# A change to a kernel

A Trainium2 kernel in Tile for eight cores. Each change is traced through the code before it is run; then its result is given, and at the end why.

## The inputs

From the reference program:

~~~python
D_MODEL = 2048
BATCH = 1
SEQ = 512
DEPTH = 1
CHUNK = 64
N_META = 16
D_RWKV = 1024
RWKV_HEAD = 64
N_RWKV_HEADS = D_RWKV // RWKV_HEAD
D_DECAY_LORA = 64
D_AAA_LORA = 64
D_CONV = 1024
CONV_GROUP = 64
CONV_WIDTH = 3
RMS_EPS = 1e-6
LNX_EPS = 64e-5
RW_COLS = 4 * D_RWKV + D_DECAY_LORA + D_AAA_LORA
CV_COLS = 4 * D_CONV
IN_COLS = RW_COLS + CV_COLS
D_MIX = D_RWKV + D_CONV
kernel_name = "hymba_rwkv7_shortconv_block"
_drawn_inputs = setup_float32
def setup_float32(seed: int = 0) -> dict:
    key = jax.random.key(0)
    ks = jax.random.split(key, 20)
    f32 = jnp.float32
    x = jax.random.normal(ks[0], (BATCH, SEQ, D_MODEL), f32)
    meta_tokens = jax.random.normal(ks[1], (N_META, D_MODEL), f32)
    norm_in_g = 1.0 + 0.05 * jax.random.normal(ks[2], (DEPTH, D_MODEL), f32)
    w_in = jax.random.normal(ks[3], (DEPTH, D_MODEL, IN_COLS), f32) * D_MODEL ** -0.5
    mu_shift = jax.random.uniform(ks[4], (DEPTH, RW_COLS), f32)
    w0 = jax.random.uniform(ks[5], (DEPTH, D_RWKV), f32, minval=-6.0, maxval=1.0)
    w_lora_up = jax.random.normal(ks[6], (DEPTH, D_DECAY_LORA, D_RWKV), f32) * D_DECAY_LORA ** -0.5
    a0 = 0.1 * jax.random.normal(ks[7], (DEPTH, D_RWKV), f32)
    a_lora_up = jax.random.normal(ks[8], (DEPTH, D_AAA_LORA, D_RWKV), f32) * D_AAA_LORA ** -0.5
    k_k = 0.85 + 0.05 * jax.random.normal(ks[9], (DEPTH, D_RWKV), f32)
    k_a = 1.0 + 0.05 * jax.random.normal(ks[10], (DEPTH, D_RWKV), f32)
    r_k = 0.1 * jax.random.normal(ks[11], (DEPTH, N_RWKV_HEADS, RWKV_HEAD), f32)
    lnx_g = 1.0 + 0.05 * jax.random.normal(ks[12], (DEPTH, D_RWKV), f32)
    lnx_b = 0.01 * jax.random.normal(ks[13], (DEPTH, D_RWKV), f32)
    conv_w = jax.random.normal(ks[14], (DEPTH, CONV_WIDTH, D_CONV), f32) * CONV_WIDTH ** -0.5
    w_out = jax.random.normal(ks[15], (DEPTH, D_MIX, D_MODEL), f32) * D_MIX ** -0.5
    norm_f_g = 1.0 + 0.05 * jax.random.normal(ks[16], (D_MODEL,), f32)
    return {"x": x, "meta_tokens": meta_tokens, "norm_in_g": norm_in_g, "w_in": w_in,
            "mu_shift": mu_shift, "w0": w0, "w_lora_up": w_lora_up, "a0": a0,
            "a_lora_up": a_lora_up, "k_k": k_k, "k_a": k_a, "r_k": r_k,
            "lnx_g": lnx_g, "lnx_b": lnx_b, "conv_w": conv_w, "w_out": w_out,
            "norm_f_g": norm_f_g}
def setup_float32(seed=0):
    import zlib
    import numpy as np
    out = dict(_drawn_inputs(seed))
    spreads = {}
    factors = {'w_lora_up': 3.754,
     'a0': 5.063,
     'k_k': 12.272,
     'k_a': 3.761,
     'lnx_g': 3.981,
     'lnx_b': 28.445}
    for name, (base, spread) in spreads.items():
        noise = np.random.default_rng([zlib.crc32(name.encode()), seed]).standard_normal(out[name].shape)
        drawn = base * np.exp(spread * noise) if base else spread * noise
        out[name] = __import__('jax').numpy.asarray(drawn.astype(out[name].dtype))
    for name, factor in factors.items():
        out[name] = (out[name] * factor).astype(out[name].dtype)
    return out
def setup_inputs():
    return {k: jnp.asarray(v).astype(jnp.bfloat16) for k, v in setup_float32(0).items()}
~~~

## The kernel

This version passes the check below.

~~~python
import numpy as np
import ml_dtypes
from concourse import mybir
import concourse.bass as bass
from concourse.libnrt import PhysicalAddress, get_dma_mask_from_physical
SH = ("core_a", "core_b", "hbm")
GROUPS = [list(range(8))]
BF = mybir.dt.bfloat16
F32 = mybir.dt.float32
AF = mybir.ActivationFunctionType
ALU = mybir.AluOpType
L, NM, D = 528, 16, 2048
HL = 264
def input_shard_spec():
    return {
        "w0": (None, SH), "a0": (None, SH), "k_k": (None, SH), "k_a": (None, SH),
        "r_k": (None, SH, None), "lnx_g": (None, SH), "lnx_b": (None, SH),
        "conv_w": (None, None, SH), "w_lora_up": (None, None, SH), "a_lora_up": (None, None, SH),
        "w_out": (None, None, SH), "norm_f_g": (SH,),
    }
def _consts():
    c = {}
    i64 = np.zeros((128, 64)); cen = np.zeros((128, 64)); mn = np.zeros((128, 128)); mb = np.zeros((128, 64)); mi = np.zeros((128, 64))
    t = np.arange(64)
    for h in range(2):
        for s in range(64):
            p = 64 * h + s
            i64[p, s] = 1
            cen[p, :] = -1.0 / 64
            cen[p, s] += 1
            mn[p, :64] = -1.0 * (t < s); mn[p, 64:] = -1.0 * (s < t)
            mb[p] = s < t
            mi[p] = s <= t
    c["i64"] = i64; c["cen"] = cen; c["mn"] = mn; c["mb"] = mb; c["mi"] = mi
    bo = np.zeros((128, 128)); bo[:64, :64] = 1; bo[64:, 64:] = 1
    c["bones"] = bo; c["bmean"] = bo / 64
    off, cur = {}, 0
    for k, v in c.items():
        off[k] = (cur, v.shape[1]); cur += v.shape[1]
    return np.concatenate(list(c.values()), 1), off
def _select():
    s = np.zeros((8, 82, 66 + 32))
    for r in range(8):
        for t in range(66):
            s[r, t if (r or t >= 16) else 66 + t, t] = 1
        s[r, :32, 66:] = np.eye(32)
    return s.reshape(8 * 82, 98)
def _peer(arm, r):
    node_base = arm.logical - arm.logical % 8
    for q in range(8):
        pa = PhysicalAddress.from_phys(arm.pa.host_device_id * 8 + q, node_id=arm.node_id_4)
        if pa.to_logical() == node_base + r:
            return pa
def kernel(tc, ins, outs):
    nc = tc.nc
    V, S, P, T = nc.vector, nc.scalar, nc.gpsimd, nc.tensor
    pid = nc.partition_id()
    out = outs[0]
    x, meta, w_in = ins["x"][0], ins["meta_tokens"], ins["w_in"][0]
    cst, off = _consts()
    cdram = nc.inline_tensor(cst.astype(ml_dtypes.bfloat16), name="cst_tab")
    sdram = nc.inline_tensor(_select().astype(ml_dtypes.bfloat16), name="sel_tab")
    from contextlib import ExitStack
    with ExitStack() as es:
        sb = es.enter_context(tc.sbuf_pool(name="sb", bufs=1))
        wk = es.enter_context(tc.sbuf_pool(name="wk", bufs=2))
        pp = es.enter_context(tc.psum_pool(name="pp", bufs=2))
        pr = es.enter_context(tc.psum_pool(name="pr", bufs=1))
        def tl(name, shape, dt=BF):
            return sb.tile(shape, dt, name=name)
        def pslot(name, shape, dt=F32):
            return pp.tile(shape, dt, name=name, tag="pp")
        xm = tl("xm", [82, D])
        sel = tl("sel", [82, 98])
        prg = tl("prg", [16, 128])
        prow = tl("prow", [16, 128])
        ct = tl("ct", [128, cst.shape[1]])
        C = {k: ct[:, o:o + n] for k, (o, n) in off.items()}
        dma = nc.sync.dma_start
        dma(out=xm[16:66, :], in_=x[bass.ds(pid * 66, 50), :])
        before = nc.s_assert_within(pid * 66 - ((pid + 7) >> 3) * 16, 0, 446, skip_runtime_bounds_check_because="66 r - 16 for r in 1..7, 0 for r = 0")
        dma(out=xm[0:16, :], in_=x[bass.ds(before, 16), :])
        dma(out=xm[66:82, :], in_=meta[:, :])
        dma(out=sel[:], in_=sdram[bass.ds(pid * 82, 82), :])
        dma(out=prg[:], in_=ins["norm_in_g"][0].rearrange("(k c) -> k c", c=128))
        wv = w_in.rearrange("(k p) c -> p k c", p=128)
        order = ["lo", "k", "v", "r", "g", "hc", "Cg", "gc", "Bg"]
        colbase = {"r": 0, "k": 1024, "v": 2048, "g": 3072, "Bg": 4224, "Cg": 5248, "hc": 6272, "gc": 7296}
        wt = {}
        def loadw(j):
            wt[j] = wk.tile([128, 16, 128], BF, name=f"w_{j}", tag="w", bufs=5)
            dma(out=wt[j][:], in_=wv[:, :, 4096:4224] if j == "lo" else wv[:, :, bass.ds(pid * 128 + colbase[j], 128)])
        loadw("lo")
        dma(out=ct[:], in_=cdram[:, :])
        V.memset(prow[:], 0.0)
        dma(out=prow[4:5, :], in_=ins["mu_shift"][:, 4096:4224])
        for j, nm in enumerate(["w0", "a0"]):
            dma(out=prow[5 + j:6 + j, :], in_=ins[nm][:, :])
        lup = tl("lup", [128, 128])
        dma(out=lup[0:64, :], in_=ins["w_lora_up"][0])
        loadw("k")
        dma(out=lup[64:128, :], in_=ins["a_lora_up"][0])
        dma(out=prow[0:4, :], in_=ins["mu_shift"][0, 0:4096].rearrange("(j c) -> j c", j=4)[:, bass.ds(pid * 128, 128)])
        for j, nm in enumerate(["k_k", "k_a"]):
            dma(out=prow[7 + j:8 + j, :], in_=ins[nm][:, :])
        dma(out=prow[9:10, :], in_=ins["r_k"][:].rearrange("a h n -> a (h n)"))
        dma(out=prow[10:11, :], in_=ins["lnx_g"][:, :])
        loadw("v")
        dma(out=prow[11:12, :], in_=ins["lnx_b"][:, :])
        dma(out=prow[12:15, :], in_=ins["conv_w"][0])
        for j in order[3:]:
            loadw(j)
        wo = tl("wo", [128, 16, 256])
        dma(out=wo[:], in_=ins["w_out"][0].rearrange("(k p) c -> p k c", p=128))
        xres = tl("xres", [128, 4, 256])
        dma(out=xres[:], in_=x.rearrange("(i p) c -> p i c", p=128)[:, :, bass.ds(pid * 256, 256)])
        gf = tl("gf", [128, 256])
        dma(out=gf[:], in_=ins["norm_f_g"][:].unsqueeze(0).to_broadcast([128, 256]))
        mine = tl("mine", [128, 16, 66])
        agh = [tl(f"agh{j}", [128, 8, 4, 66]) for j in range(4)]
        zsb = tl("zsb", [128, 66]); agz = tl("agz", [128, 8, 66])
        mix, ag = {}, {}
        MK = [("c", 0), ("c", 1), ("r", 0), ("r", 1)]
        for b, hf in MK:
            mix[b, hf] = tl(f"mix{b}{hf}", [128, 256])
            ag[b, hf] = tl(f"ag{b}{hf}", [128, 8, 256])
        gb = tl("gb", [128, 4, 8, 258], mybir.dt.uint16)
        gbB, gbF = gb[:].bitcast(BF), gb[:].bitcast(F32)
        cc = es.enter_context(tc.collective(replica_groups=GROUPS, sems=13,
                                            shared_outs=[t[:] for t in agh] + [agz[:]] + [ag[k][:] for k in MK] + [gb[:]]))
        sem = dict(zip(["h0", "h1", "h2", "h3", "z"] + MK + [0, 1, 2, 3], cc.sems))
        def gather(key, dst, src):
            inc = cc.remote_dma_broadcast_einops(dst, src, remote_sem=sem[key], repeat="R p f -> S p R f")
            cc.wait_inc(sem[key], inc, acquire=[dst])
        epsb = tl("epsb", [128, 3], F32)
        V.memset(epsb[:, 0:1], 1e-6)
        V.memset(epsb[:, 1:2], 64e-5)
        V.memset(epsb[:, 2:3], 12.0 * float(np.log(2.0)))
        eps_in, eps_ln, b_kk = epsb[:, 0:1], epsb[:, 1:2], epsb[:, 2:3]
        dum = tl("dum", [128, 1], F32)
        S.activation(dum[:], epsb[:, 0:1], AF.Ln)
        smask = tl("smask", [128, L])
        P.memset(smask[:], 1.0)
        P.memset(smask[:, 0:1], 0.0)
        P.memset(smask[:, 16:L:64], 0.0)
        P.memset(gbF, 0.0)
        ss = tl("ss", [82, 2], F32)
        junk = tl("junk", [128, 2, 1024])
        S.activation(junk[0:82, 0], xm[:, 0:1024], AF.Square, accum_out=ss[:, 0:1])
        V.scalar_tensor_tensor(junk[0:82, 1], in0=xm[:, 1024:2048], scalar=1.0, in1=xm[:, 1024:2048], op0=ALU.mult, op1=ALU.mult, accum_out=ss[:, 1:2])
        sbias = tl("sbias", [82, 1], F32)
        V.tensor_scalar(sbias[:], ss[:, 1:2], 1.0 / D, 1e-6, op0=ALU.mult, op1=ALU.add)
        rs = tl("rs", [82, 1], F32)
        S.activation(rs[:], ss[:, 0:1], AF.Ln, scale=1.0 / D, bias=sbias[:])
        S.activation(rs[:], rs[:], AF.Exp, scale=-0.5)
        dh = tl("dh", [82, 66]); dl = tl("dl", [82, 66])
        V.tensor_scalar(dh[:], sel[:, 0:66], rs[:], None, op0=ALU.mult)
        V.scalar_tensor_tensor(dl[:], in0=sel[:, 0:66], scalar=rs[:], in1=dh[:], op0=ALU.mult, op1=ALU.subtract)
        psg = pslot("psg", [128, 16], BF)
        T.transpose(psg[:], prg[:], sel[0:16, 66:82])
        gin = tl("gin", [128, 16], F32)
        V.tensor_copy(gin[:], psg[:])
        for j in range(4):
            pt = pr.tile([128, 4, 66], F32, name="xp", tag=["a1", "b1", "a2", "b2"][j])
            for kk in range(4):
                k = 4 * j + kk
                T.matmul(pt[:, kk], lhsT=xm[:, 128 * k:128 * k + 128], rhs=dh[:], start=True, stop=False)
                T.matmul(pt[:, kk], lhsT=xm[:, 128 * k:128 * k + 128], rhs=dl[:], start=False, stop=True)
            if j != 1:
                V.tensor_tensor(mine[:, 4 * j:4 * j + 4], in0=pt[:], in1=gin[:, 4 * j:4 * j + 4].unsqueeze(2).to_broadcast([128, 4, 66]), op=ALU.mult)
            else:
                for kk in range(4):
                    S.activation(mine[:, 4 * j + kk], pt[:, kk], AF.Copy, scale=gin[:, 4 * j + kk:4 * j + kk + 1])
            gather(f"h{j}", agh[j][:].rearrange("p r k t -> p r (k t)"), mine[:, 4 * j:4 * j + 4].rearrange("p k t -> p (k t)"))
        pz = pslot("pz", [128, 66])
        for k in range(16):
            T.matmul(pz[:], lhsT=wt["lo"][:, k, :], rhs=mine[:, k], start=k == 0, stop=k == 15)
        S.activation(zsb[:], pz[:], AF.Copy)
        gather("z", agz[:], zsb[:])
        agzf = agz[:].rearrange("p r t -> p (r t)")
        prm = tl("prm", [128, 16], F32)
        pst = pslot("pst", [128, 16], BF)
        T.transpose(pst[:], prow[:], sel[0:16, 66:82])
        V.tensor_copy(prm[:], pst[:])
        col = lambda j: prm[:, j:j + 1]
        mu1 = tl("mu1", [128, 5], F32)
        V.tensor_scalar(mu1[:], prm[:, 0:5], -1.0, 1.0, op0=ALU.mult, op1=ALU.add)
        hw = tl("hw", [128, 4], F32)
        V.tensor_scalar(hw[:], prm[:, 5:9], 0.5, None, op0=ALU.mult)
        ka1 = tl("ka1", [128, 1], F32)
        V.tensor_scalar(ka1[:], prm[:, 8:9], -0.5, 1.0, op0=ALU.mult, op1=ALU.add)
        cwh = tl("cwh", [128, 3], F32)
        V.tensor_scalar(cwh[:], prm[:, 12:15], 0.5, None, op0=ALU.mult)
        h2 = lambda ap: ap.rearrange("p (a b) -> p a b", a=2)
        def proj(j):
            ps = pslot("psp", [128, 2, 512])
            for k in range(16):
                for a in range(2):
                    T.matmul(ps[:, a, 0:HL].rearrange("p (r t) -> p r t", r=4), lhsT=wt[j][:, k, :], rhs=agh[k // 4][:, 4 * a:4 * a + 4, k % 4, :],
                             start=k == 0, stop=k == 15)
            return ps[:, :, 0:HL]
        def shift(j, src, mi):
            t1 = wk.tile([128, L + 2], BF, name="t1")
            V.memset(t1[:, 0:1], 0.0)
            S.activation(h2(t1[:, 1:L + 1]), src, AF.Copy, scale=col(mi))
            o = tl(f"p_{j}", [128, L])
            V.scalar_tensor_tensor(h2(o[:]), in0=src, scalar=mu1[:, mi:mi + 1], in1=h2(t1[:, 0:L]), op0=ALU.mult, op1=ALU.add)
            return o
        lo = shift("lo", h2(agzf), 4)
        tw = tl("tw", [64, L])
        S.activation(tw[:], lo[0:64, :], AF.Tanh)
        def up(rows, src):
            ps = pslot("psp", [128, 2, 512])
            for a in range(2):
                T.matmul(ps[:, a, 0:HL], lhsT=lup[rows, :], rhs=src[:, a * HL:(a + 1) * HL], start=True, stop=True)
            return ps[:, :, 0:HL]
        zw = up(slice(0, 64), tw[:])
        th = tl("th", [128, L], F32)
        S.activation(h2(th[:]), zw, AF.Tanh, scale=0.5, bias=hw[:, 0:1])
        za = up(slice(64, 128), lo[64:128, :])
        tha = tl("tha", [128, L])
        S.activation(h2(tha[:]), za, AF.Tanh, scale=0.5, bias=hw[:, 1:2])
        c5 = float(0.5 * np.exp(-0.5))
        lw = tl("lw", [128, L], F32)
        V.tensor_scalar(lw[:], th[:], -c5, -c5, op0=ALU.mult, op1=ALU.add)
        cum = tl("cum", [128, L], F32)
        V.tensor_tensor_scan(cum[:], smask[:], lw[:], 0.0, op0=ALU.mult, op1=ALU.add)
        Pb = tl("Pb", [128, L + 2])
        V.memset(Pb[:, 0:1], 1.0)
        S.activation(Pb[:, 1:L + 1], cum[:], AF.Exp)
        Pn = tl("Pn", [128, L])
        S.activation(Pn[:], cum[:], AF.Exp, scale=-1.0)
        PC = tl("PC", [128, 9], F32)
        S.activation(PC[:], cum[:, 15:L:64], AF.Exp)
        kPe = tl("kPe", [128, L])
        V.tensor_scalar(kPe[:], Pb[:, 0:L], col(7), None, op0=ALU.mult)
        V.tensor_copy(kPe[:, 16:L:64], col(7).to_broadcast([128, 8]))
        aa = tl("aa", [128, L]); fk = tl("fk", [128, L]); kaP = tl("kaP", [128, L]); fkP = tl("fkP", [128, L])
        V.tensor_scalar(aa[:], tha[:], 0.5, 0.5, op0=ALU.mult, op1=ALU.add)
        V.scalar_tensor_tensor(kaP[:], in0=aa[:], scalar=col(7), in1=Pn[:], op0=ALU.mult, op1=ALU.mult)
        V.tensor_scalar(fk[:], tha[:], hw[:, 3:4], ka1[:], op0=ALU.mult, op1=ALU.add)
        V.tensor_tensor(fkP[:], in0=fk[:], in1=Pn[:], op=ALU.mult)
        kt = shift("k", proj("k"), 1)
        sq = tl("sq", [128, L])
        S.activation(sq[:], kt[:], AF.Square, scale=col(7))
        n2 = pslot("n2", [128, 2, 512])
        for a in range(2):
            T.matmul(n2[:, a, 0:HL], lhsT=C["bones"], rhs=sq[:, a * HL:(a + 1) * HL], start=True, stop=True)
        n2s = tl("n2s", [128, L], F32)
        V.tensor_scalar(h2(n2s[:]), n2[:, :, 0:HL], 1e-24, None, op0=ALU.max)
        S.activation(n2s[:], n2s[:], AF.Ln, scale=float(2.0 ** 24))
        ri = tl("ri", [128, L])
        S.activation(ri[:], n2s[:], AF.Exp, scale=-0.5, bias=b_kk)
        kr = tl("kr", [128, L])
        V.tensor_tensor(kr[:], in0=kt[:], in1=ri[:], op=ALU.mult)
        al = tl("al", [128, L]); be = tl("be", [128, L]); ka = tl("ka", [128, L])
        V.tensor_tensor(al[:], in0=kr[:], in1=kPe[:], op=ALU.mult)
        V.tensor_tensor(be[:], in0=kr[:], in1=kaP[:], op=ALU.mult)
        V.tensor_tensor(ka[:], in0=kt[:], in1=fkP[:], op=ALU.mult)
        hs = lambda h, n: slice(64 * h, 64 * h + n)
        class Grp:
            def __init__(g, gi, t0, n, c, tags):
                g.gi, g.t0, g.n, g.c, g.tags = gi, t0, n, c, tags
                g.ci = {0: 0, 1: 1, 2: 5}[gi]
                g.steps = 3 if gi == 2 else n
                g.rows = [hs(0, c), hs(1, c)] if c < 64 else [slice(0, 128)]
            def t(g, q):
                return slice(g.t0 + q * g.c, g.t0 + (q + 1) * g.c)
            def ps(g, nm, shape, w):
                return pr.tile(shape, F32, name=nm, tag=g.tags[w])
            def sbt(g, nm, shape, bufs=1):
                return wk.tile(shape, BF, name=f"{nm}_{g.gi}", bufs=bufs)
            def each(g, fn):
                for q in range(g.n):
                    for h in range(2):
                        fn(q, hs(h, g.c), hs(h, 64))
            def inverse(g):
                n, c = g.n, g.c
                pN = g.ps("pN", [128, 2, n, c], 0)
                def f(q, o, ch):
                    T.matmul(pN[o, 0, q], lhsT=al[ch, g.t(q)], rhs=be[ch, g.t(q)], start=True, stop=True)
                    T.matmul(pN[o, 1, q], lhsT=be[ch, g.t(q)], rhs=al[ch, g.t(q)], start=True, stop=True)
                g.each(f)
                PQ = g.sbt("PQ", [128, 2, n, c], 2)
                mn = C["mn"].rearrange("p (a b) -> p a b", a=2)
                for rw in g.rows:
                    m = rw.stop - rw.start
                    V.tensor_tensor(PQ[rw], in0=pN[rw], in1=mn[rw, :, 0:c].unsqueeze(2).to_broadcast([m, 2, n, c]), op=ALU.mult)
                yield
                pB = g.ps("pB", [128, n, c], 1)
                g.each(lambda q, o, ch: T.matmul(pB[o, q], lhsT=ka[ch, g.t(q)], rhs=al[ch, g.t(q)], start=True, stop=True))
                g.B3 = g.sbt("B3", [128, n, c])
                R = g.sbt("R", [128, n, c], 2)
                for rw in g.rows:
                    m = rw.stop - rw.start
                    V.tensor_tensor(R[rw], in0=PQ[rw, 1], in1=C["i64"][rw, 0:c].unsqueeze(1).to_broadcast([m, n, c]), op=ALU.add)
                    V.tensor_tensor(g.B3[rw], in0=pB[rw], in1=C["mb"][rw, 0:c].unsqueeze(1).to_broadcast([m, n, c]), op=ALU.mult)
                g.tr = g.sbt("tr", [128, 4, n, 64])
                p4 = pslot("p4", [128, 3, n, 64] if n == 4 else [128, 3, n, 64])
                for w, src in enumerate([al, be, ka]):
                    g.each(lambda q, o, ch: T.matmul(p4[o, w, q], lhsT=src[ch, g.t(q)], rhs=C["i64"][ch, :], start=True, stop=True))
                for rw in g.rows:
                    S.activation(g.tr[rw, 0:3], p4[rw], AF.Copy)
                yield
                m_ = 2
                while m_ < c:
                    kk = 2 if 2 * m_ < c else 1
                    pn = g.ps("pn", [128, 2, n, c], 0)
                    def f(q, o, ch):
                        T.matmul(pn[o, 0, q], lhsT=PQ[o, 1, q], rhs=PQ[o, 0, q], start=True, stop=True)
                        if kk == 2:
                            T.matmul(pn[o, 1, q], lhsT=PQ[o, 0, q], rhs=PQ[o, 1, q], start=True, stop=True)
                    g.each(f)
                    PQ = g.sbt("PQ", [128, 2, n, c], 2)
                    for rw in g.rows:
                        S.activation(PQ[rw, 0:kk], pn[rw, 0:kk], AF.Copy)
                    pR = g.ps("pR", [128, n, c], 1)
                    g.each(lambda q, o, ch: T.matmul(pR[o, q], lhsT=PQ[o, 0, q], rhs=R[o, q], start=True, stop=True))
                    Rn = g.sbt("R", [128, n, c], 2)
                    for rw in g.rows:
                        V.tensor_tensor(Rn[rw], in0=pR[rw], in1=R[rw], op=ALU.add)
                    R = Rn
                    m_ *= 2
                    yield
                g.R = R
            def values(g):
                n, c = g.n, g.c
                pv = pslot("pv", [128, 2, 512])
                tv = pv[:, 0, 0:n * 64].rearrange("p (a b) -> p a b", a=n)
                lv = pv[:, 1, 0:n * 64].rearrange("p (a b) -> p a b", a=n)
                g.each(lambda q, o, ch: T.matmul(tv[o, q], lhsT=v_[ch, g.t(q)], rhs=C["cen"][ch, :], start=True, stop=True))
                for rw in g.rows:
                    S.activation(g.tr[rw, 3], tv[rw], AF.Copy)
                LV = g.sbt("LV", [128, n, 64])
                g.each(lambda q, o, ch: T.matmul(lv[o, q], lhsT=g.B3[o, q], rhs=g.tr[o, 3, q], start=True, stop=True))
                for rw in g.rows:
                    S.activation(LV[rw], lv[rw], AF.Copy)
                yield
                pw = g.ps("pw", [128, 2, n, 64], 0)
                def f(q, o, ch):
                    T.matmul(pw[o, 0, q], lhsT=g.R[o, q], rhs=g.tr[o, 0, q], start=True, stop=True)
                    T.matmul(pw[o, 1, q], lhsT=g.R[o, q], rhs=LV[o, q], start=True, stop=True)
                g.each(f)
                g.WU = g.sbt("WU", [128, 2, n, 64])
                for rw in g.rows:
                    V.tensor_scalar(g.WU[rw, 0], pw[rw, 0], -1.0, None, op0=ALU.mult)
                    S.activation(g.WU[rw, 1], pw[rw, 1], AF.Copy, scale=-1.0)
                yield
                if g.gi:
                    pg = g.ps("pg", [128, n, 64], 1)
                    g.each(lambda q, o, ch: T.matmul(pg[ch, q], lhsT=g.WU[o, 0, q], rhs=g.tr[o, 1, q], start=True, stop=True))
                    g.GT = g.sbt("GT", [128, n, 64])
                    V.tensor_tensor(g.GT[:], in0=pg[:], in1=C["i64"].unsqueeze(1).to_broadcast([128, n, 64]), op=ALU.add)
                g.pS = g.ps("pS", [128, n, 64], 0)
                def f(q, o, ch):
                    if q == g.steps:
                        return
                    T.matmul(g.pS[ch, q], lhsT=g.tr[o, 2, q], rhs=g.tr[o, 3, q], start=True, stop=False)
                    T.matmul(g.pS[ch, q], lhsT=g.tr[o, 1, q], rhs=g.WU[o, 1, q], start=False, stop=True)
                g.each(f)
                g.Dp = wk.tile([128, n, 64], F32, name=f"Dp_{g.gi}", bufs=1)
                V.tensor_tensor(g.Dp[:, 0:g.steps], in0=g.pS[:, 0:g.steps], in1=PC[:, g.ci:g.ci + g.steps].unsqueeze(2).to_broadcast([128, g.steps, 64]), op=ALU.mult)
                yield
            def chain(g, Sp, ci):
                g.S = [Sp]
                for q in range(g.steps):
                    Sn = tl(f"S{ci + q}", [128, 64])
                    if Sp is None:
                        V.tensor_copy(Sn[:], g.Dp[:, q])
                    else:
                        pc = g.ps("pc", [128, 64], 0)
                        for h in range(2):
                            ch = hs(h, 64)
                            T.matmul(pc[ch], lhsT=g.GT[ch, q], rhs=Sp[ch], start=True, stop=True)
                        V.scalar_tensor_tensor(Sn[:], in0=pc[:], scalar=PC[:, ci + q:ci + q + 1], in1=g.Dp[:, q], op0=ALU.mult, op1=ALU.add)
                    Sp = Sn
                    g.S.append(Sp)
                return Sp
            def outputs(g):
                n, c = g.n, g.c
                pX = g.ps("pX", [128, 2, n, c], 1)
                def f(q, o, ch):
                    T.matmul(pX[o, 0, q], lhsT=ka[ch, g.t(q)], rhs=rho[ch, g.t(q)], start=True, stop=True)
                    T.matmul(pX[o, 1, q], lhsT=be[ch, g.t(q)], rhs=rho[ch, g.t(q)], start=True, stop=True)
                g.each(f)
                X = g.sbt("X", [128, 2, n, c])
                V.tensor_tensor(X[:], in0=pX[:], in1=C["mi"].unsqueeze(1).unsqueeze(1).to_broadcast([128, 2, n, c]), op=ALU.mult)
                yield
                pq = g.ps("pq", [128, n, c], 1)
                def f(q, o, ch):
                    T.matmul(pq[ch, q], lhsT=g.WU[o, 0, q], rhs=X[o, 1, q], start=True, stop=True)
                g.each(f)
                Q = g.sbt("Q", [128, n, c])
                V.tensor_tensor(Q[:], in0=pq[:], in1=rho[:, g.t0:g.t0 + n * c].rearrange("p (a b) -> p a b", a=n), op=ALU.add)
                yield
                g.py = g.ps("py", [128, n, c], 1)
                def f(q, o, ch):
                    T.matmul(g.py[ch, q], lhsT=g.tr[o, 3, q], rhs=X[o, 0, q], start=q == 0, stop=False)
                    T.matmul(g.py[ch, q], lhsT=g.WU[o, 1, q], rhs=X[o, 1, q], start=False, stop=False)
                    T.matmul(g.py[ch, q], lhsT=g.S[q][ch], rhs=Q[ch, q], start=False, stop=q == n - 1)
                g.each(f)
                yield
        def lockstep(*gens):
            gens = list(gens)
            while gens:
                gens = [g for g in gens if next(g, 0) != 0]
        g0 = Grp(0, 0, 1, 16, ("a2", "b2")); g1 = Grp(1, 16, 4, 64, ("a1", "b1")); g2 = Grp(2, 272, 4, 64, ("a2", "b2"))
        lockstep(g0.inverse(), g1.inverse(), g2.inverse())
        v_ = shift("v", proj("v"), 2)
        lockstep(g0.values(), g1.values(), g2.values())
        S0 = g0.chain(None, 0)
        S1 = g1.chain(S0, 1)
        g2.chain(S1, 5)
        r_ = shift("r", proj("r"), 0)
        rho = tl("rho", [128, L])
        V.tensor_tensor(rho[:], in0=r_[:], in1=Pb[:, 1:L + 1], op=ALU.mult)
        kp = tl("kp", [128, L]); rk1 = tl("rk1", [128, 512])
        P.tensor_tensor(kp[:], in0=kt[:], in1=fk[:], op=ALU.mult)
        lockstep(g1.outputs(), g2.outputs())
        ysq = tl("ysq", [128, 512]); ysb = tl("ysb", [128, 512])
        for hf, g in enumerate((g1, g2)):
            sl = slice(256 * hf, 256 * hf + 256)
            S.activation(ysq[:, sl], g.py[:].rearrange("p a b -> p (a b)"), AF.Square)
            V.tensor_copy(ysb[:, sl], g.py[:].rearrange("p a b -> p (a b)"))
        V.scalar_tensor_tensor(rk1[:], in0=r_[:, 16:L], scalar=col(9), in1=kp[:, 16:L], op0=ALU.mult, op1=ALU.mult)
        pbn = pslot("pbn", [128, 512])
        T.matmul(pbn[:], lhsT=C["bones"], rhs=rk1[:], start=True, stop=True)
        bon = tl("bon", [128, 512])
        V.tensor_tensor(bon[:], in0=pbn[:], in1=v_[:, 16:L], op=ALU.mult)
        g_ = shift("g", proj("g"), 3)
        tg = tl("tg", [128, 512]); sg = tl("sg", [128, 512])
        S.activation(tg[:], g_[:, 16:L], AF.Tanh, scale=0.5)
        V.tensor_scalar(tg[:], tg[:], 0.5, 0.5, op0=ALU.mult, op1=ALU.add)
        V.tensor_tensor(sg[:], in0=tg[:], in1=g_[:, 16:L], op=ALU.mult)
        psc = proj("gc")
        tgc = tl("tgc", [128, L]); sgc = tl("sgc", [128, L])
        S.activation(h2(tgc[:]), psc, AF.Tanh, scale=0.5)
        V.scalar_tensor_tensor(h2(sgc[:]), in0=h2(tgc[:]), scalar=1.0, in1=psc, op0=ALU.add, op1=ALU.mult)
        hc = tl("hc", [128, L])
        S.activation(h2(hc[:]), proj("hc"), AF.Copy)
        u = tl("u", [128, L])
        V.tensor_tensor(h2(u[:]), in0=h2(hc[:]), in1=proj("Cg"), op=ALU.mult)
        c1 = tl("c1", [128, 512]); c2 = tl("c2", [128, L])
        V.tensor_scalar(c1[:], u[:, 16:L], cwh[:, 2:3], None, op0=ALU.mult)
        V.scalar_tensor_tensor(c1[:], in0=u[:, 15:L - 1], scalar=cwh[:, 1:2], in1=c1[:], op0=ALU.mult, op1=ALU.add)
        V.scalar_tensor_tensor(c1[:], in0=u[:, 14:L - 2], scalar=cwh[:, 0:1], in1=c1[:], op0=ALU.mult, op1=ALU.add)
        V.tensor_tensor(c2[:, 16:L], in0=c1[:], in1=sgc[:, 16:L], op=ALU.mult)
        for hf in range(2):
            sl = slice(256 * hf, 256 * hf + 256)
            pv = pslot("pv", [128, 256])
            T.matmul(pv[:], lhsT=C["bmean"], rhs=ysq[:, sl], start=True, stop=True)
            rst = wk.tile([128, 256], F32, name="rst"); rsb = wk.tile([128, 256], BF, name="rsb")
            S.activation(rst[:], pv[:], AF.Ln, bias=eps_ln)
            S.activation(rsb[:], rst[:], AF.Exp, scale=-0.5)
            yn = wk.tile([128, 256], BF, name="yn")
            V.tensor_tensor(yn[:], in0=ysb[:, sl], in1=rsb[:], op=ALU.mult)
            V.scalar_tensor_tensor(yn[:], in0=yn[:], scalar=col(10), in1=bon[:, sl], op0=ALU.mult, op1=ALU.add)
            V.scalar_tensor_tensor(mix["r", hf][:], in0=yn[:], scalar=col(11), in1=sg[:, sl], op0=ALU.add, op1=ALU.mult)
            gather(("r", hf), ag["r", hf][:], mix["r", hf][:])
        pbg = proj("Bg")
        V.tensor_tensor(mix["c", 0][:, 0:248], in0=c2[:, 16:264], in1=pbg[:, 0, 16:264], op=ALU.mult)
        V.tensor_tensor(mix["c", 0][:, 248:256], in0=c2[:, 264:272], in1=pbg[:, 1, 0:8], op=ALU.mult)
        gather(("c", 0), ag["c", 0][:], mix["c", 0][:])
        V.tensor_tensor(mix["c", 1][:], in0=c2[:, 272:528], in1=pbg[:, 1, 8:264], op=ALU.mult)
        gather(("c", 1), ag["c", 1][:], mix["c", 1][:])
        po = [pr.tile([128, 256], F32, name=f"po{i}", tag=["a1", "b1", "a2", "b2"][i]) for i in range(4)]
        for b in ("r", "c"):
            for hf in range(2):
                for r in range(8):
                    for i2 in range(2):
                        T.matmul(po[2 * hf + i2][:], lhsT=ag[b, hf][:, r, 128 * i2:128 * i2 + 128], rhs=wo[:, r + (8 if b == "c" else 0), :],
                                 start=(b, r) == ("r", 0), stop=(b, r) == ("c", 7))
        for i in range(4):
            hh = wk.tile([128, 256], F32, name="hh")
            V.tensor_tensor(hh[:], in0=po[i][:], in1=xres[:, i, :], op=ALU.add)
            S.activation(junk[:, 0, 0:256], hh[:], AF.Square, accum_out=gbF[:, i, 0, 128:129])
            V.tensor_tensor(gbB[:, i, 0, 0:256], in0=hh[:], in1=gf[:], op=ALU.mult)
            for arm in tc.SwitchCoreId([mybir.EngineType.Pool], n=128):
                me = arm.logical % 8
                dst = _peer(arm, 0)
                if me:
                    cc.remote_dma(gb[:, i, me, :], gb[:, i, 0, :], remote_sem=sem[i], pid=dst.pnc, routing_id=dst.rid,
                                  dma_engine_mask=get_dma_mask_from_physical(arm.pa.phys, dst.phys))
                else:
                    tot = sum(bin(get_dma_mask_from_physical(_peer(arm, r).phys, dst.phys)).count("1") for r in range(1, 8))
                    cc.wait_entry_barrier(synchronizes=[gb[:]])
                    cc.wait_inc(sem[i], tot, acquire=[gb[:, i]])
        for i in range(4):
            s8 = wk.tile([128, 1], F32, name="s8")
            V.reduce_sum(s8[:], gbF[:, i, :, 128], axis=mybir.AxisListType.X)
            S.activation(s8[:], s8[:], AF.Ln, scale=1.0 / D, bias=eps_in)
            S.activation(s8[:], s8[:], AF.Exp, scale=-0.5)
            ot = wk.tile([128, 8, 256], BF, name="ot")
            V.tensor_scalar(ot[:], gbB[:, i, :, 0:256], s8[:], None, op0=ALU.mult)
            nc.sync.dma_start(out=out[0, 128 * i:128 * i + 128, :], in_=ot[:].rearrange("p a b -> p (a b)"))
~~~

## The check

Each version is built for the chip and then run in the instruction-level simulator with its race detector on. The run must end, and the outputs must be finite and agree with the reference within bounds. A version can fail by a data race, a semaphore race, a deadlock, NaN or inf, wrong values, a read of memory that it has not written, or a refusal by the build. The simulator fills memory that was never written with NaN and refuses most reads of bytes that still belong to an earlier tile. Tile gives a tile its slot at its first write; tiles of one tag take their slots in the order in which the code first writes them, while other ready work may be reordered; a deadlock over slots is found when the kernel is built.

## Change 1, to the kernel above

~~~diff
--- before.py
+++ after.py
@@ -70,6 +70,18 @@
             return sb.tile(shape, dt, name=name)
         def pslot(name, shape, dt=F32):
             return pp.tile(shape, dt, name=name, tag="pp")
+        def pbank(name, shape, tag, dt=F32):
+            return pr.tile(shape, dt, name=name, tag=tag)
+        def after(late, *early):
+            for e in early:
+                tc.add_manual_dep(late.ins, e.ins.name, mybir.DependencyInfo(mybir.DependencyClass.NoSync, mybir.DependencyReason.DATA), reason="order")
+        LNEXP, EXPTANH = "natural_log_exp_and_others", "exp_and_others"
+        S.preload_act_table_set(LNEXP)
+        warm = tl("warm", [128, 256])
+        V.memset(warm[:], 1.0)
+        pwm = pslot("pwm", [128, 2, 512])
+        for i in range(16):
+            T.matmul(pwm[:, i % 2, 0:256], lhsT=warm[:, 0:128], rhs=warm[:], start=True, stop=True)
         xm = tl("xm", [82, D])
         sel = tl("sel", [82, 98])
         prg = tl("prg", [16, 128])
@@ -77,48 +89,50 @@
         ct = tl("ct", [128, cst.shape[1]])
         C = {k: ct[:, o:o + n] for k, (o, n) in off.items()}
         dma = nc.sync.dma_start
+        wv = w_in.rearrange("(k p) c -> p k c", p=128)
+        colbase = {"r": 0, "k": 1024, "v": 2048, "g": 3072, "Bg": 4224, "Cg": 5248, "hc": 6272, "gc": 7296}
+        wt = {}
+        mine = tl("mine", [128, 16, 66]); zsb = tl("zsb", [128, 66])
+        def loadw(j, gate=None):
+            wt[j] = wk.tile([128, 16, 128], BF, name=f"w_{j}", tag="w", bufs=5)
+            if gate is not None:
+                V.tensor_copy(wt[j][0:1, 0, 0:1], gate)
+            dma(out=wt[j][:], in_=wv[:, :, 4096:4224] if j == "lo" else wv[:, :, bass.ds(pid * 128 + colbase[j], 128)])
+        dma(out=xm[66:82, :], in_=meta[:, :])
+        dma(out=prg[:], in_=ins["norm_in_g"][0].rearrange("(k c) -> k c", c=128))
         dma(out=xm[16:66, :], in_=x[bass.ds(pid * 66, 50), :])
         before = nc.s_assert_within(pid * 66 - ((pid + 7) >> 3) * 16, 0, 446, skip_runtime_bounds_check_because="66 r - 16 for r in 1..7, 0 for r = 0")
         dma(out=xm[0:16, :], in_=x[bass.ds(before, 16), :])
-        dma(out=xm[66:82, :], in_=meta[:, :])
         dma(out=sel[:], in_=sdram[bass.ds(pid * 82, 82), :])
-        dma(out=prg[:], in_=ins["norm_in_g"][0].rearrange("(k c) -> k c", c=128))
-        wv = w_in.rearrange("(k p) c -> p k c", p=128)
-        order = ["lo", "k", "v", "r", "g", "hc", "Cg", "gc", "Bg"]
-        colbase = {"r": 0, "k": 1024, "v": 2048, "g": 3072, "Bg": 4224, "Cg": 5248, "hc": 6272, "gc": 7296}
-        wt = {}
-        def loadw(j):
-            wt[j] = wk.tile([128, 16, 128], BF, name=f"w_{j}", tag="w", bufs=5)
-            dma(out=wt[j][:], in_=wv[:, :, 4096:4224] if j == "lo" else wv[:, :, bass.ds(pid * 128 + colbase[j], 128)])
-        loadw("lo")
+        loadw("k")
         dma(out=ct[:], in_=cdram[:, :])
+        lup = tl("lup", [128, 128])
+        dma(out=lup[0:64, :], in_=ins["w_lora_up"][0])
+        dma(out=lup[64:128, :], in_=ins["a_lora_up"][0])
         V.memset(prow[:], 0.0)
         dma(out=prow[4:5, :], in_=ins["mu_shift"][:, 4096:4224])
-        for j, nm in enumerate(["w0", "a0"]):
+        for j, nm in enumerate(["w0", "a0", "k_k", "k_a"]):
             dma(out=prow[5 + j:6 + j, :], in_=ins[nm][:, :])
-        lup = tl("lup", [128, 128])
-        dma(out=lup[0:64, :], in_=ins["w_lora_up"][0])
-        loadw("k")
-        dma(out=lup[64:128, :], in_=ins["a_lora_up"][0])
         dma(out=prow[0:4, :], in_=ins["mu_shift"][0, 0:4096].rearrange("(j c) -> j c", j=4)[:, bass.ds(pid * 128, 128)])
-        for j, nm in enumerate(["k_k", "k_a"]):
-            dma(out=prow[7 + j:8 + j, :], in_=ins[nm][:, :])
         dma(out=prow[9:10, :], in_=ins["r_k"][:].rearrange("a h n -> a (h n)"))
         dma(out=prow[10:11, :], in_=ins["lnx_g"][:, :])
-        loadw("v")
         dma(out=prow[11:12, :], in_=ins["lnx_b"][:, :])
         dma(out=prow[12:15, :], in_=ins["conv_w"][0])
-        for j in order[3:]:
-            loadw(j)
+        def late_loads():
+            loadw("v", mine[0:1, 15, 0:1])
+            loadw("lo")
+            loadw("r")
+            loadw("g", zsb[0:1, 0:1])
+            for j in ["gc", "hc", "Cg", "Bg"]:
+                loadw(j)
+            dma(out=wo[:], in_=ins["w_out"][0].rearrange("(k p) c -> p k c", p=128))
+            dma(out=xres[:], in_=x.rearrange("(i p) c -> p i c", p=128)[:, :, bass.ds(pid * 256, 256)])
+            dma(out=gf[:], in_=ins["norm_f_g"][:].unsqueeze(0).to_broadcast([128, 256]))
         wo = tl("wo", [128, 16, 256])
-        dma(out=wo[:], in_=ins["w_out"][0].rearrange("(k p) c -> p k c", p=128))
         xres = tl("xres", [128, 4, 256])
-        dma(out=xres[:], in_=x.rearrange("(i p) c -> p i c", p=128)[:, :, bass.ds(pid * 256, 256)])
         gf = tl("gf", [128, 256])
-        dma(out=gf[:], in_=ins["norm_f_g"][:].unsqueeze(0).to_broadcast([128, 256]))
-        mine = tl("mine", [128, 16, 66])
         agh = [tl(f"agh{j}", [128, 8, 4, 66]) for j in range(4)]
-        zsb = tl("zsb", [128, 66]); agz = tl("agz", [128, 8, 66])
+        agz = tl("agz", [128, 8, 66])
         mix, ag = {}, {}
         MK = [("c", 0), ("c", 1), ("r", 0), ("r", 1)]
         for b, hf in MK:
@@ -137,13 +151,10 @@
         V.memset(epsb[:, 1:2], 64e-5)
         V.memset(epsb[:, 2:3], 12.0 * float(np.log(2.0)))
         eps_in, eps_ln, b_kk = epsb[:, 0:1], epsb[:, 1:2], epsb[:, 2:3]
-        dum = tl("dum", [128, 1], F32)
-        S.activation(dum[:], epsb[:, 0:1], AF.Ln)
         smask = tl("smask", [128, L])
         P.memset(smask[:], 1.0)
         P.memset(smask[:, 0:1], 0.0)
         P.memset(smask[:, 16:L:64], 0.0)
-        P.memset(gbF, 0.0)
         ss = tl("ss", [82, 2], F32)
         junk = tl("junk", [128, 2, 1024])
         S.activation(junk[0:82, 0], xm[:, 0:1024], AF.Square, accum_out=ss[:, 0:1])
@@ -156,7 +167,7 @@
         dh = tl("dh", [82, 66]); dl = tl("dl", [82, 66])
         V.tensor_scalar(dh[:], sel[:, 0:66], rs[:], None, op0=ALU.mult)
         V.scalar_tensor_tensor(dl[:], in0=sel[:, 0:66], scalar=rs[:], in1=dh[:], op0=ALU.mult, op1=ALU.subtract)
-        psg = pslot("psg", [128, 16], BF)
+        psg = pbank("psg", [128, 16], "b2", BF)
         T.transpose(psg[:], prg[:], sel[0:16, 66:82])
         gin = tl("gin", [128, 16], F32)
         V.tensor_copy(gin[:], psg[:])
@@ -172,14 +183,9 @@
                 for kk in range(4):
                     S.activation(mine[:, 4 * j + kk], pt[:, kk], AF.Copy, scale=gin[:, 4 * j + kk:4 * j + kk + 1])
             gather(f"h{j}", agh[j][:].rearrange("p r k t -> p r (k t)"), mine[:, 4 * j:4 * j + 4].rearrange("p k t -> p (k t)"))
-        pz = pslot("pz", [128, 66])
-        for k in range(16):
-            T.matmul(pz[:], lhsT=wt["lo"][:, k, :], rhs=mine[:, k], start=k == 0, stop=k == 15)
-        S.activation(zsb[:], pz[:], AF.Copy)
-        gather("z", agz[:], zsb[:])
-        agzf = agz[:].rearrange("p r t -> p (r t)")
+        late_loads()
         prm = tl("prm", [128, 16], F32)
-        pst = pslot("pst", [128, 16], BF)
+        pst = pbank("pst", [128, 16], "a1", BF)
         T.transpose(pst[:], prow[:], sel[0:16, 66:82])
         V.tensor_copy(prm[:], pst[:])
         col = lambda j: prm[:, j:j + 1]
@@ -206,20 +212,38 @@
             o = tl(f"p_{j}", [128, L])
             V.scalar_tensor_tensor(h2(o[:]), in0=src, scalar=mu1[:, mi:mi + 1], in1=h2(t1[:, 0:L]), op0=ALU.mult, op1=ALU.add)
             return o
+        kt = shift("k", proj("k"), 1)
+        sq = tl("sq", [128, L])
+        S.activation(sq[:], kt[:], AF.Square, scale=col(7))
+        n2s = tl("n2s", [128, L], F32)
+        for a in range(2):
+            sl = slice(a * HL, (a + 1) * HL)
+            n2 = pbank("n2", [128, HL], ("a1", "b1")[a])
+            T.matmul(n2[:], lhsT=C["bones"], rhs=sq[:, sl], start=True, stop=True)
+            V.tensor_scalar(n2s[:, sl], n2[:], 1e-24, None, op0=ALU.max)
+        S.activation(n2s[:], n2s[:], AF.Ln, scale=float(2.0 ** 24))
+        ri = tl("ri", [128, L])
+        ri_i = S.activation(ri[:], n2s[:], AF.Exp, scale=-0.5, bias=b_kk)
+        after(S.preload_act_table_set(EXPTANH), ri_i)
+        kr = tl("kr", [128, L])
+        V.tensor_tensor(kr[:], in0=kt[:], in1=ri[:], op=ALU.mult)
+        pz = pbank("pz", [128, 66], "a1")
+        for k in range(16):
+            T.matmul(pz[:], lhsT=wt["lo"][:, k, :], rhs=mine[:, k], start=k == 0, stop=k == 15)
+        S.activation(zsb[:], pz[:], AF.Copy)
+        gather("z", agz[:], zsb[:])
+        agzf = agz[:].rearrange("p r t -> p (r t)")
         lo = shift("lo", h2(agzf), 4)
         tw = tl("tw", [64, L])
         S.activation(tw[:], lo[0:64, :], AF.Tanh)
-        def up(rows, src):
-            ps = pslot("psp", [128, 2, 512])
+        th = tl("th", [128, L], F32)
+        tha = tl("tha", [128, L])
+        for rows, src, dst, bi, tags in ((slice(0, 64), tw[:], th, 0, ("a2", "b2")), (slice(64, 128), lo[64:128, :], tha, 1, ("a1", "b1"))):
             for a in range(2):
-                T.matmul(ps[:, a, 0:HL], lhsT=lup[rows, :], rhs=src[:, a * HL:(a + 1) * HL], start=True, stop=True)
-            return ps[:, :, 0:HL]
-        zw = up(slice(0, 64), tw[:])
-        th = tl("th", [128, L], F32)
-        S.activation(h2(th[:]), zw, AF.Tanh, scale=0.5, bias=hw[:, 0:1])
-        za = up(slice(64, 128), lo[64:128, :])
-        tha = tl("tha", [128, L])
-        S.activation(h2(tha[:]), za, AF.Tanh, scale=0.5, bias=hw[:, 1:2])
+                sl = slice(a * HL, (a + 1) * HL)
+                ps = pbank("pup", [128, HL], tags[a])
+                T.matmul(ps[:], lhsT=lup[rows, :], rhs=src[:, sl], start=True, stop=True)
+                S.activation(dst[:, sl], ps[:], AF.Tanh, scale=0.5, bias=hw[:, bi:bi + 1])
         c5 = float(0.5 * np.exp(-0.5))
         lw = tl("lw", [128, L], F32)
         V.tensor_scalar(lw[:], th[:], -c5, -c5, op0=ALU.mult, op1=ALU.add)
@@ -240,19 +264,6 @@
         V.scalar_tensor_tensor(kaP[:], in0=aa[:], scalar=col(7), in1=Pn[:], op0=ALU.mult, op1=ALU.mult)
         V.tensor_scalar(fk[:], tha[:], hw[:, 3:4], ka1[:], op0=ALU.mult, op1=ALU.add)
         V.tensor_tensor(fkP[:], in0=fk[:], in1=Pn[:], op=ALU.mult)
-        kt = shift("k", proj("k"), 1)
-        sq = tl("sq", [128, L])
-        S.activation(sq[:], kt[:], AF.Square, scale=col(7))
-        n2 = pslot("n2", [128, 2, 512])
-        for a in range(2):
-            T.matmul(n2[:, a, 0:HL], lhsT=C["bones"], rhs=sq[:, a * HL:(a + 1) * HL], start=True, stop=True)
-        n2s = tl("n2s", [128, L], F32)
-        V.tensor_scalar(h2(n2s[:]), n2[:, :, 0:HL], 1e-24, None, op0=ALU.max)
-        S.activation(n2s[:], n2s[:], AF.Ln, scale=float(2.0 ** 24))
-        ri = tl("ri", [128, L])
-        S.activation(ri[:], n2s[:], AF.Exp, scale=-0.5, bias=b_kk)
-        kr = tl("kr", [128, L])
-        V.tensor_tensor(kr[:], in0=kt[:], in1=ri[:], op=ALU.mult)
         al = tl("al", [128, L]); be = tl("be", [128, L]); ka = tl("ka", [128, L])
         V.tensor_tensor(al[:], in0=kr[:], in1=kPe[:], op=ALU.mult)
         V.tensor_tensor(be[:], in0=kr[:], in1=kaP[:], op=ALU.mult)
@@ -287,20 +298,26 @@
                     m = rw.stop - rw.start
                     V.tensor_tensor(PQ[rw], in0=pN[rw], in1=mn[rw, :, 0:c].unsqueeze(2).to_broadcast([m, 2, n, c]), op=ALU.mult)
                 yield
-                pB = g.ps("pB", [128, n, c], 1)
-                g.each(lambda q, o, ch: T.matmul(pB[o, q], lhsT=ka[ch, g.t(q)], rhs=al[ch, g.t(q)], start=True, stop=True))
+                pB = g.ps("pB", [128, 512], 1)
+                pb_ = pB[:, 0:n * c].rearrange("p (a b) -> p a b", a=n); pk = pB[:, 256:256 + n * 64].rearrange("p (a b) -> p a b", a=n)
+                def f(q, o, ch):
+                    T.matmul(pb_[o, q], lhsT=ka[ch, g.t(q)], rhs=al[ch, g.t(q)], start=True, stop=True)
+                    T.matmul(pk[o, q], lhsT=ka[ch, g.t(q)], rhs=C["i64"][ch, :], start=True, stop=True)
+                g.each(f)
                 g.B3 = g.sbt("B3", [128, n, c])
                 R = g.sbt("R", [128, n, c], 2)
+                g.tr = g.sbt("tr", [128, 4, n, 64])
                 for rw in g.rows:
                     m = rw.stop - rw.start
                     V.tensor_tensor(R[rw], in0=PQ[rw, 1], in1=C["i64"][rw, 0:c].unsqueeze(1).to_broadcast([m, n, c]), op=ALU.add)
-                    V.tensor_tensor(g.B3[rw], in0=pB[rw], in1=C["mb"][rw, 0:c].unsqueeze(1).to_broadcast([m, n, c]), op=ALU.mult)
-                g.tr = g.sbt("tr", [128, 4, n, 64])
-                p4 = pslot("p4", [128, 3, n, 64] if n == 4 else [128, 3, n, 64])
-                for w, src in enumerate([al, be, ka]):
+                    V.tensor_tensor(g.B3[rw], in0=pb_[rw], in1=C["mb"][rw, 0:c].unsqueeze(1).to_broadcast([m, n, c]), op=ALU.mult)
+                    S.activation(g.tr[rw, 2], pk[rw], AF.Copy)
+                yield
+                p4 = g.ps("p4", [128, 2, n, 64], 1)
+                for w, src in enumerate([al, be]):
                     g.each(lambda q, o, ch: T.matmul(p4[o, w, q], lhsT=src[ch, g.t(q)], rhs=C["i64"][ch, :], start=True, stop=True))
                 for rw in g.rows:
-                    S.activation(g.tr[rw, 0:3], p4[rw], AF.Copy)
+                    S.activation(g.tr[rw, 0:2], p4[rw], AF.Copy)
                 yield
                 m_ = 2
                 while m_ < c:
@@ -325,9 +342,9 @@
                 g.R = R
             def values(g):
                 n, c = g.n, g.c
-                pv = pslot("pv", [128, 2, 512])
-                tv = pv[:, 0, 0:n * 64].rearrange("p (a b) -> p a b", a=n)
-                lv = pv[:, 1, 0:n * 64].rearrange("p (a b) -> p a b", a=n)
+                pv = g.ps("pv", [128, 512], 1)
+                tv = pv[:, 0:n * 64].rearrange("p (a b) -> p a b", a=n)
+                lv = pv[:, 256:256 + n * 64].rearrange("p (a b) -> p a b", a=n)
                 g.each(lambda q, o, ch: T.matmul(tv[o, q], lhsT=v_[ch, g.t(q)], rhs=C["cen"][ch, :], start=True, stop=True))
                 for rw in g.rows:
                     S.activation(g.tr[rw, 3], tv[rw], AF.Copy)
@@ -405,8 +422,8 @@
             while gens:
                 gens = [g for g in gens if next(g, 0) != 0]
         g0 = Grp(0, 0, 1, 16, ("a2", "b2")); g1 = Grp(1, 16, 4, 64, ("a1", "b1")); g2 = Grp(2, 272, 4, 64, ("a2", "b2"))
+        v_ = shift("v", proj("v"), 2)
         lockstep(g0.inverse(), g1.inverse(), g2.inverse())
-        v_ = shift("v", proj("v"), 2)
         lockstep(g0.values(), g1.values(), g2.values())
         S0 = g0.chain(None, 0)
         S1 = g1.chain(S0, 1)
@@ -423,18 +440,18 @@
             S.activation(ysq[:, sl], g.py[:].rearrange("p a b -> p (a b)"), AF.Square)
             V.tensor_copy(ysb[:, sl], g.py[:].rearrange("p a b -> p (a b)"))
         V.scalar_tensor_tensor(rk1[:], in0=r_[:, 16:L], scalar=col(9), in1=kp[:, 16:L], op0=ALU.mult, op1=ALU.mult)
-        pbn = pslot("pbn", [128, 512])
+        pbn = pbank("pbn", [128, 512], "a1")
         T.matmul(pbn[:], lhsT=C["bones"], rhs=rk1[:], start=True, stop=True)
         bon = tl("bon", [128, 512])
         V.tensor_tensor(bon[:], in0=pbn[:], in1=v_[:, 16:L], op=ALU.mult)
         g_ = shift("g", proj("g"), 3)
         tg = tl("tg", [128, 512]); sg = tl("sg", [128, 512])
-        S.activation(tg[:], g_[:, 16:L], AF.Tanh, scale=0.5)
+        tg_i = S.activation(tg[:], g_[:, 16:L], AF.Tanh, scale=0.5)
         V.tensor_scalar(tg[:], tg[:], 0.5, 0.5, op0=ALU.mult, op1=ALU.add)
         V.tensor_tensor(sg[:], in0=tg[:], in1=g_[:, 16:L], op=ALU.mult)
         psc = proj("gc")
         tgc = tl("tgc", [128, L]); sgc = tl("sgc", [128, L])
-        S.activation(h2(tgc[:]), psc, AF.Tanh, scale=0.5)
+        tgc_i = S.activation(h2(tgc[:]), psc, AF.Tanh, scale=0.5)
         V.scalar_tensor_tensor(h2(sgc[:]), in0=h2(tgc[:]), scalar=1.0, in1=psc, op0=ALU.add, op1=ALU.mult)
         hc = tl("hc", [128, L])
         S.activation(h2(hc[:]), proj("hc"), AF.Copy)
@@ -445,12 +462,15 @@
         V.scalar_tensor_tensor(c1[:], in0=u[:, 15:L - 1], scalar=cwh[:, 1:2], in1=c1[:], op0=ALU.mult, op1=ALU.add)
         V.scalar_tensor_tensor(c1[:], in0=u[:, 14:L - 2], scalar=cwh[:, 0:1], in1=c1[:], op0=ALU.mult, op1=ALU.add)
         V.tensor_tensor(c2[:, 16:L], in0=c1[:], in1=sgc[:, 16:L], op=ALU.mult)
+        P.memset(gbF, 0.0)
+        pre3 = S.preload_act_table_set(LNEXP)
+        after(pre3, tgc_i, tg_i)
         for hf in range(2):
             sl = slice(256 * hf, 256 * hf + 256)
-            pv = pslot("pv", [128, 256])
+            pv = pbank("pv", [128, 256], ("a1", "a2")[hf])
             T.matmul(pv[:], lhsT=C["bmean"], rhs=ysq[:, sl], start=True, stop=True)
             rst = wk.tile([128, 256], F32, name="rst"); rsb = wk.tile([128, 256], BF, name="rsb")
-            S.activation(rst[:], pv[:], AF.Ln, bias=eps_ln)
+            after(S.activation(rst[:], pv[:], AF.Ln, bias=eps_ln), pre3)
             S.activation(rsb[:], rst[:], AF.Exp, scale=-0.5)
             yn = wk.tile([128, 256], BF, name="yn")
             V.tensor_tensor(yn[:], in0=ysb[:, sl], in1=rsb[:], op=ALU.mult)
~~~

### Trace

1. The hunks, in diff order.
- Head: adds `pbank` (pool `pr`), `after`, an activation table preload, tile `warm`, tile `pwm` (tag `pp`) and 16 matmuls.
- Loads: `mine` and `zsb` are allocated early; `loadw` gains a `gate`; `k` is loaded first; `late_loads` holds v, lo, r, g, gc, hc, Cg, Bg (tag `w`, bufs=5), then `wo`, `xres`, `gf`.
- `dum` is removed, and `P.memset(gbF, 0.0)` leaves the start.
- `psg` goes to tag b2 and `pst` to a1. The `pz` block is removed there and `late_loads()` stands in its place.
- The `kt` to `kr` block moves up, `n2` is split over a1/b1, `pz` follows on a1, and `pup` uses four tags.
- `inverse`: `pB` becomes [128, 512] and also holds `pk`; `p4` shrinks to [128, 2, n, 64] on the group's tag 1.
- `values`: `pv` becomes one bank. `proj("v")` moves before the inverses.
- `pbn`, the late `pv`, the late `gbF` memset and the table preload edges.

2. Warm-up. `V.memset(warm[:], 1.0)` writes all 256 columns before the matmuls read `warm[:, 0:128]` and `warm[:]`. Trip 0 writes bank 0 of `pwm`, trip 1 bank 1, trip 15 bank 1, each with 256 fp32 = 1 KiB. Every matmul has `start=True`, and nothing reads `pwm`. No uninitialised operand arises.

3. PSUM size. Pool `pp` has two slots of [128, 2, 512] fp32, 4 KiB or two banks each, so four banks. Pool `pr` has four tags of one bank. The total is 8 banks. The new `p4` for n = 4 is 2*4*64*4 = 2048 bytes, exactly one bank. `pB` is 512*4 = 2048 bytes, also one. This closes.

4. The `w` tag. First writes in code order are k, v, lo, r, g for five slots. Then gc needs k's tile released, which follows `proj("k")`. The later tiles hc, Cg and Bg need v, lo and r to be finished with. Does `proj("v")` need anything behind gc on the sync queue? The v load is issued before gc, so it does not. `wo`, `xres` and `gf` sit behind Bg and are used only at the end. No slot cycle appears in these loads.

5. The first gate. `loadw("v", mine[0:1, 15, 0:1])` runs `V.tensor_copy(wt[j][0:1, 0, 0:1], gate)`. Who writes `mine[:, 15]`? The j = 3 trip of the xp loop writes `mine[:, 12:16]` with `V.tensor_tensor(mine[:, 4 * j:4 * j + 4], ...)`. That loop stands before `late_loads()`. The gated read has a writer in front of it, and the DMA over the same weight tile then follows the copy as a write after a write.

6. The second gate. `loadw("g", zsb[0:1, 0:1])` reads `zsb` on VectorE. Who writes `zsb`? The printed writers are one line: `S.activation(zsb[:], pz[:], AF.Copy)`. Before the change it stood directly after the xp loop. Now the diff deletes it there, puts `late_loads()` at that place, and adds it again after `V.tensor_tensor(kr[:], ...)`. So the code order is:
- `mine = tl(...); zsb = tl("zsb", [128, 66])`: a name only, no bytes written;
- xp loop;
- `late_loads()`, containing the read of `zsb[0:1, 0:1]`;
- `kt`, `sq`, `n2s`, `ri`, `kr`;
- the 16 `pz` matmuls, then the write of `zsb`.

7. Could the gate still be taken as a wait for the later write? Tile records read-after-write from the history of accesses as instructions are traced. At the trace of the gate copy the history of `zsb` is empty, so no RAW edge can be made. The later activation becomes a write after this read instead. The function body is defined early, but it is its call that traces the copy, and the call is before the writer. There is one call only. Nor is there a memset or DMA into `zsb`: the memsets printed go to `prow`, `epsb`, `smask`, `gbF`, `t1`, `Pb` and `warm`. The copy therefore reads bytes that no instruction has written. Tile also gives a slot at a first write, and this tile has had none at that point.

8. Would the value matter? The copied element is overwritten by the w_g DMA, so the value itself would not reach the output. The check nevertheless fails a version on the read of unwritten memory itself, so the harmless destination does not save it.

9. The remaining places. The `kt` block needs `col(7)`, `mu1` and `agh`: `prm` and `mu1` are computed after `late_loads()` and before `shift("k", ...)`, and `C["bones"]` comes from the early `ct` load. `n2` trip a = 0 uses a1 columns 0:264, a = 1 uses b1 columns 264:528; both halves of `n2s` are written before the `Ln`.

10. `pB` sharing. For n = 4, c = 64, `pb_` takes columns 0:256 and `pk` 256:512. For group 0 they take 0:16 and 256:320. Both matmuls use `start=True`. By the Trainium skill's "PSUM — Partial Sum Buffer", such a matmul clears written bits across the bank and not data. No partial sum is open here, so earlier results stand. `tv` and `lv` in `pv` are disjoint in the same manner. `g.tr` slots 0:2, 2 and 3 are all written before `values` uses them.

11. `v_` moves before the inverses and reads only `wt["v"]` and `agh`, with `mu1` and `prm` ready. `pbn` on a1 follows the reads of group 1's `py`; the late `pv` tiles on a1 and a2 come after `pbn` and group 2's `py` in code.

12. The `gbF` memset. It is now traced after the h and z gathers but before the r and c ones. On core 0, peers write `gb[:, i, me, :]`. They do so only after they have core 0's mix gathers. Is the memset complete before core 0 sends those? The printed lines place no explicit wait between them, and the queue and ready signals used by `cc` are not shown. This stays a possible second fault on core 0, not a certain one. On the other cores the local reads of all eight slots are still covered by the memset.

13. Ranking. The gate read of `zsb` in step 6 occurs on every core and every schedule, because its only writer is traced after it. It is met well before the final exchange of step 12. The forecast is a failure as a read of memory never written. A builder that turns the unallocated read into a slot stall, or the NaN fill being reported as such, is the lesser alternative.

Verdict before the run: it reads memory that it has not written, or goes out of bounds (chance of passing: 4 in 100).

### Result

The version read memory that it had not written, or went out of bounds.

~~~text
concourse.bass_interp.WorkerFailure: Worker process crashed during simulation: 1 (exit code 1), 2 (exit code 1), 3 (exit code 1), 4 (exit code 1), 5 (exit code 1), 6 (exit code 1), 7 (exit code 1), 8 (exit code 1)
Worker 1 raised RuntimeError: Attempt to read data for sbuf tensor zsb_139 (id: 13) accessed memory that's uninitialized
(The other workers' errors are in this exception's `raised`, and on stderr.)
~~~

## Trying a fix

Step 6 found this fault: worker 1's message names `zsb_139`, the tile that `loadw("g", zsb[0:1, 0:1])` reads inside `late_loads()`, before the activation writes it. All eight workers crashed. The gated load and those after it must be traced behind that write; this keeps the gate's purpose.

~~~diff
--- before.py
+++ after.py
@@ -123,4 +123,5 @@
             loadw("lo")
             loadw("r")
+        def last_loads():
             loadw("g", zsb[0:1, 0:1])
             for j in ["gc", "hc", "Cg", "Bg"]:
@@ -233,4 +234,5 @@
         S.activation(zsb[:], pz[:], AF.Copy)
         gather("z", agz[:], zsb[:])
+        last_loads()
         agzf = agz[:].rearrange("p r t -> p (r t)")
         lo = shift("lo", h2(agzf), 4)
~~~

The gate copy now follows the activation that writes `zsb`, so it gets a true read after write. First writes of tag `w` keep the order k, v, lo, r, g, gc, hc, Cg, Bg, and the loads of v, lo and r stand before the split, so no slot cycle arises. The remaining risk is the late `gbF` memset on core 0, which the first fault may have hidden, besides numerical or PSUM faults in the reshaped stages. Chance of passing: 66 in 100.

The patched version passed the check.

The run confirms that the read of `zsb` was the fault and that the late `gbF` memset raised no report; it was not run on a chip. The patch cures it and keeps the gate, giving up no part of the change. "The gated load and those after it must be traced behind that write" is too wide: of these loads, the g load alone reads `zsb`. The others stay behind it in sequence. No other gate lacks a writer.

## Why change 1 failed

The stated check refuses a read of memory never written, and outside loops Tile by itself makes a read wait for a write of its bytes only if that write is traced before it. Before the change `loadw` had no gate, and the printed reader of `zsb`, the z gather, stood directly after the activation.

On a chip the stale element would land in `wt["g"]`, and `dma(out=wt[j][:], ...)` then overwrites the whole tile, ordered after the copy. By the code only the checker objects; the lost gate would change timing alone (not run).

The trace in hindsight. The forecast was right. Step 6 decided it by setting the call of `late_loads()` against the single writer of `zsb`, and steps 7 and 8 followed it correctly.

Step 9 is false where it says "a = 1 uses b1 columns 264:528". `n2` is `pbank("n2", [128, HL], ...)`, so each PSUM tile has columns 0:264; 264:528 are the columns of `sq` and `n2s`.

Step 11 gives a true code order but does not name the tiles that last held the slots. `py` is `g.ps("py", [128, n, c], 1)`, so it lies on b1 for group 1 and on b2 for group 2. Before `pbn` on a1, and before the late `pv` on a2, the tile of that tag is the chain's `pc`.

Step 12 left its doubt on unprinted queue and signal behaviour and did not weigh the printed `cc.wait_entry_barrier(synchronizes=[gb[:]])`. The patched version has the same late `P.memset(gbF, 0.0)`, so the simulator reported no fault there; that settles nothing about the chip.

To carry over. When a change adds a read of a tile, such as a copy that makes a load wait, or moves that tile's producer, check that the call which traces the read stands after a write of the bytes it reads, since the tile's name alone gives no bytes and no dependency.
